# A change to a kernel

A Trainium2 kernel in raw Bass. Each change is traced through the code before it is run; then its result is given, and at the end why.

## The inputs

From the reference program:

~~~python
D_MODEL = 1024
BATCH = 1
SEQ = 256
DEPTH = 2
GRID_W = 64
CTX_LEN = 256
HEAD_DIM = 64
A_Q_HEADS = 8
A_KV_HEADS = 2
B_HEADS = 4
B_KEY_DIM = 128
B_VAL_DIM = 128
HGRN_CHUNK = 32
C_HEADS = 16
NA_ROWS = 8
NA_COLS = 16
D_FF = 2816
CONV_W = 3
ROPE_THETA = 10000.0
Q_BLOCK = 128
EPS = 1e-6
ATTN_SCALE = HEAD_DIM ** -0.5
HGRN_SCALE = B_KEY_DIM ** -0.5
N_EVEN = (DEPTH + 1) // 2
N_ODD = DEPTH // 2
A_Q_W = A_Q_HEADS * HEAD_DIM
A_KV_W = A_KV_HEADS * HEAD_DIM
B_K_W = B_HEADS * B_KEY_DIM
B_V_W = B_HEADS * B_VAL_DIM
EVEN_IN_W = A_Q_W + 2 * A_KV_W + 3 * B_K_W + 2 * B_V_W
EVEN_SPLITS = (A_Q_W, A_Q_W + A_KV_W, A_Q_W + 2 * A_KV_W, A_Q_W + 2 * A_KV_W + B_K_W,
               A_Q_W + 2 * A_KV_W + 2 * B_K_W, A_Q_W + 2 * A_KV_W + 3 * B_K_W,
               A_Q_W + 2 * A_KV_W + 3 * B_K_W + B_V_W)
EVEN_OUT_W = A_Q_W + B_V_W
C_W = C_HEADS * HEAD_DIM
CHUNK = 64
N_BRANCH = 3
POOL_GROUPS = 4
POOL_GW = 128
POOL_W = POOL_GROUPS * POOL_GW
ML_HEADS = 4
ML_DH = 128
def setup_inputs(seed=0):
    out = dict(first_inputs(seed))
    for name, value in second_inputs(seed + 1).items():
        if name != "x":
            out[name + "_2"] = value
    return out
def setup_inputs(seed=0):
    import zlib
    import numpy as np
    out = dict(_drawn_inputs(seed))
    spreads = {}
    factors = {'even_q_norm': 3.875,
     'even_k_norm': 3.469,
     'odd_rpb': 4.942,
     'ml_b_i_2': 64.0,
     'moe_b_router_2': 6.178,
     'ml_norm_g_2': 3.133}
    for name, (base, spread) in spreads.items():
        noise = np.random.default_rng([zlib.crc32(name.encode()), seed]).standard_normal(out[name].shape)
        drawn = base * np.exp(spread * noise) if base else spread * noise
        out[name] = __import__('jax').numpy.asarray(drawn.astype(out[name].dtype))
    for name, factor in factors.items():
        out[name] = (out[name] * factor).astype(out[name].dtype)
    return out
~~~

## The kernel

This version passes the check below. Parts that the changes do not touch are left out, as marked.

~~~python
import numpy as np
import concourse.bass as bass
from concourse import mybir
from contextlib import ExitStack
P = 128
D, T, TC = 1024, 256, 512
KT = D // P
DEPTH = 2
A_HEADS, A_KV, DH = 8, 2, 64
B_HEADS, DK = 4, 128
C_HEADS = 16
GRID_W, NA_ROWS, NA_COLS = 64, 8, 16
# ... lines 13 to 18 left out
NEG = -1e30
CAP = 96
NSLOT, SLOT = 4, 2048
DOWN_W, EDOWN_W = FT // 2 * P, ET // 2 * P
LEVELS = (0, 1, 2, 4, 8, 16, 32, 64)
# ... lines 24 to 33 left out
def columns(parts):
    at, out = 0, {}
    for name, width in parts:
        out[name] = at
        at += width
# ... lines 39 to 45 stand in the diff
                 + [(f"n{i}_{l}", KT) for l in range(DEPTH) for i in range(4)]
                 + [("q_norm", 1), ("k_norm", 1), ("out_norm", 1)]
# ... lines 48 to 54 left out
def build(nc, dram, out):
    f32, u8, u32 = mybir.dt.float32, mybir.dt.uint8, mybir.dt.uint32
    ALU, ACT, AX = mybir.AluOpType, mybir.ActivationFunctionType, mybir.AxisListType
    base = {}
    units = {}
    at = 0
    for name, n, _ in STAGES:
        base[name], units[name] = at, n
# ... lines 63 to 66 left out
    with ctx:
        def sb(name, shape, dt=f32):
            return ctx.enter_context(nc.sbuf_tensor(name, shape, dt))
        sems = {}
        def S(name):
            if name not in sems:
                sems[name] = ctx.enter_context(nc.semaphore(name))
            return sems[name]
        ring = sb("ring", [P, NSLOT, SLOT])
        X = sb("X", [P, KT, TC])
        H = sb("H", [P, KT, TC])
        Y = sb("Y", [P, KT, TC])
        MIX = sb("MIX", [P, KT, TC])
        PROJ = sb("PROJ", [P, 12288])
        VT = sb("VT", [P, 2560])
        SC = sb("SC", [P, 2048])
        PR = sb("PR", [P, 2, TC])
        PTB = sb("PTB", [P, 2, TC])
# ... lines 85 to 98 stand in the diff
        rt = sb("rt", [P, 2, 72])
        rsel = sb("rsel", [P, 2, 2, N_EXPERTS])
        widx = sb("widx", [P, 2, 8], u32)
# ... lines 102 to 104 left out
        B = [ctx.enter_context(nc.psum_tensor(f"bank{i}", [P, 512], f32)) for i in range(8)]
        def C(name, width):
            return cst[:, CONSTS[name]:CONSTS[name] + width]
        def W(name, width):
            return par[:, PARAMS[name]:PARAMS[name] + width]
        ident, mean_d, mean_dk, mean_dh = C("ident", P), C("mean_d", P), C("mean_dk", P), C("mean_dh", P)
        ones = C("ones", P)
        eps = C("eps", 1)
        nsel = C("nsel", 12)
        def flat(ap):
            return ap.rearrange("p a b -> p (a b)")
        slot_full = [S(f"slot{i}_full") for i in range(NSLOT)]
        unit_done = S("unit_done")
        lin_free = S("lin_free")
# ... lines 119 to 125 left out
        tile_base, tb = {}, 0
# ... lines 127 to 139 left out
        def proj0(i):
            return PROJ[:, i * TC:(i + 1) * TC]
# ... lines 142 to 145 left out
        BI = VT[:, 512:2560].rearrange("p (k n) -> p k n", n=512)
# ... lines 147 to 150 left out
        ATT, ATT_OUT = [], []
# ... lines 152 to 176 left out
        att_of = [[u for u in range(len(ATT)) if ATT[u][0] == l] for l in range(4)]
# ... lines 178 to 185 left out
        def fox_bias(h, qt):
            return X[:, h, T:TC] if qt else MIX[:, h // 2, T + (h % 2) * P:T + (h % 2 + 1) * P]
# ... lines 188 to 194 stand in the diff
        def mod_bank(n):
            return B[4 + 2 * (n % 2) if n < MOD_A else 4][:, 0:2 * P]
# ... lines 197 to 212 left out
        def mix_ml(h):
            return MIX[:, h, 0:T]
        def mix_fox(h):
# ... lines 216 to 232 stand in the diff
        WD = flat(Y[0:N_EXPERTS, 0:4, :])
        HTOK = flat(MIX[:, 0:4, :]).rearrange("p (j d) -> p j d", d=D)
        XG = flat(MIX[:, 4:6, :])[:, 0:KT * CAP].rearrange("p (k n) -> p k n", n=CAP)
# ... lines 236 to 238 left out
        SELW = Y[:, 5, 0:2 * CAP].rearrange("p (j n) -> p j n", n=CAP)
# ... lines 240 to 246 left out
        def _(sp):
            sp.dma_start(fst[:, :], dram["first"]).then_inc(S("first_in"), 16)
# ... lines 249 to 263 left out
            for name, n, w in STAGES:
                src = dram[name]
# ... lines 266 to 292 left out
        def _(pe):
# ... lines 294 to 441 left out
            def gqa_step(i):
                if i < 6:
# ... lines 444 to 446 left out
                    pe.matmul(B[4 + 2 * (i % 2)][:, 0:TC], mean_dh, MIX[:, i, :], start=True, stop=True).then_inc(S("gqa_ms"), 1)
                if i >= 1:
                    pe.wait_ge(S("gqa_n"), i)
                    if i >= 3:
# ... lines 451 to 499 stand in the diff
                    for k in range(KT):
                        if lo == 0:
# ... lines 502 to 510 left out
            def mlstm(l):
# ... lines 512 to 530 left out
                def sums(h):
                    pe.wait_ge(S("ml_p"), ML_HEADS * l + h + 1)
                    if h >= 2:
                        pe.wait_ge(S("ml_h"), ML_HEADS * l + h - 1)
                    b = ml_bank("nd", h)
                    for col, left in ((0, lambda j: V2[:, j, h * P:(h + 1) * P]), (T, lambda j: ones)):
                        pe.matmul(b[:, col:col + T], left(0), MP[:, h, 0:T], start=True, stop=False)
                        mm = pe.matmul(b[:, col + P:col + T], left(1), MP[:, h, T:T + P], start=False, stop=True)
                    mm.then_inc(S("ml_nd"), 1)
# ... lines 540 to 671 left out
            u0, t0 = base["proj0"], tile_base["proj0"]
# ... lines 673 to 677 left out
                tm_unit(u0 + 11 + j, t0 + 22 + 4 * j, 4)
            pe.wait_ge(S("gqa_rot"), 6)
# ... lines 680 to 687 stand in the diff
            norm(1, TC)
            norm(2, TC)
# ... lines 690 to 737 left out
        def _(act):
# ... lines 739 to 752 left out
            def copy_out(name, tile, unit, dst, src_cols, func=ACT.Copy, scale=1.0):
                act.wait_ge(unit_done, base[name] + unit + 1)
                act.activation(dst, B[(tile_base[name] + tile) % 4][:, 0:src_cols], func, scale=scale).then_inc(lin_free, 1)
# ... lines 756 to 765 left out
            def conv_ffn(l, width):
# ... lines 767 to 769 left out
                def pair(j, it):
                    act.wait_ge(unit_done, it * NSLOT + (u0 + j + 1))
                    act.wait_ge(S("ffn_hid"), it * NSLOT + (l * FT + j + 1))
                    for t in range(2):
                        col = lambda w: cw[:, bass.ds(it * (4 * NSLOT) + 4 * (t * FT + j) + w, 1)]
                        mm = act.activation(CONV[:, j % 2, t, 0:width], B[(t0 + 2 * j + t) % 4][:, 0:width], ACT.Identity,
                                            bias=col(3), scale=col(1))
# ... lines 777 to 797 left out
            def attention(l):
                us = att_of[l]
                n0 = us[0]
                def exps(u):
# ... lines 802 to 805 left out
                    src = score_bank(l, u)[:, 0:nk] if l == 0 else biased(l, u, nk)
                    act.activation(prob(l, u)[:, 0:nk], src, ACT.Exp, bias=stat[:, u % 4:u % 4 + 1], scale=1.0 if l == 0 else -1.0,
                                   accum_out=stat[:, 4 + u % 4:5 + u % 4]).then_inc(S("att_exp"), 1)
                def turned(u):
# ... lines 810 to 813 left out
                    act.activation(PTB[:, u % 2, 0:nk], turn_bank(l, u)[:, 0:nk], ACT.Copy).then_inc(S("att_ptc"), 1)
                n, late = len(us) // 2, turn_lag(l)
                for i in range(n + late):
                    if i < n:
                        exps(us[2 * i])
                        exps(us[2 * i + 1])
# ... lines 820 to 826 stand in the diff
                    if i >= late:
# ... lines 828 to 836 left out
            def gqa_step(i):
                if i < 6:
                    act.wait_ge(lin_free, tile_base["proj0"] + i + 1 + 4)
                    act.activation(MIX[:, i, :], proj0(i), ACT.Square).then_inc(S("gqa_sq"), 1)
                if i >= 1:
                    act.wait_ge(S("gqa_ms"), i)
# ... lines 843 to 890 stand in the diff
                step(act.activation(rows[0:12, 1, :], B[5][0:12, T:TC], ACT.Abs, bias=W(f"b_f{l}", 1)[0:12]))
                step(act.activation(rows[0:12, 1, :], rows[0:12, 1, :], ACT.Exp, scale=-1.0))
                act.activation(rows[0:12, 1, :], rows[0:12, 1, :], ACT.Ln, bias=1.0).then_inc(S("ml_ln"), 1)
                act.wait_ge(S("ml_bm"), l + 1)
                act.activation(rows[0:4, 2, :], rows[0:4, 2, :], ACT.Exp, scale=-1.0).then_inc(S("ml_rows"), 1)
            def mlstm(l):
                def weights(h):
                    act.wait_ge(S("ml_w"), ML_HEADS * l + h + 1)
                    act.activation(MW[:, h, :], MW[:, h, :], ACT.Exp).then_inc(S("ml_e"), 1)
                def square(h):
                    act.wait_ge(S("ml_h"), ML_HEADS * l + h + 1)
                    act.activation(MW[:, h, 0:T], MH[:, h, :], ACT.Square).then_inc(S("ml_sq"), 1)
                def rms(h):
                    act.wait_ge(S("ml_ms"), ML_HEADS * l + h + 1)
                    act.activation(MP[:, h, 0:T], ml_bank("bc", h)[:, 0:T], ACT.Sqrt, bias=eps).then_inc(S("ml_rt"), 1)
# ... lines 906 to 933 left out
            act.activation(cs[:, :, 0:2], fst[:, 0:2 * KT].rearrange("p (k s) -> p k s", s=2), ACT.Silu).then_inc(S("cs_ready"), 1)
# ... lines 935 to 941 left out
            act.wait_ge(S("consts_in"), 16)
# ... lines 943 to 960 stand in the diff
            root(1, TC)
# ... lines 962 to 1063 left out
        def _(dve):
# ... lines 1065 to 1107 left out
            def attention(l):
                us = att_of[l]
                def maxima(u):
# ... lines 1111 to 1116 left out
                    else:
# ... lines 1118 to 1121 left out
                        ins = dve.tensor_tensor_reduce(biased(l, u, nk), s, added, -1.0, 3e38, ALU.add, ALU.min, top)
# ... lines 1123 to 1149 left out
            def gqa_prep():
                step(dve.tensor_scalar(qw[:, :], W("q_norm", 1), float(DH) ** -0.5, None, ALU.mult))
                tmp = SC[:, 0:T]
                for i in range(7):
                    if i < 6:
# ... lines 1155 to 1157 left out
                        dve.scalar_tensor_tensor(out=proj0(i), in0=proj0(i), scalar=qw[:, 0:1] if i < 4 else W("k_norm", 1),
                                                 in1=r, op0=ALU.mult, op1=ALU.mult).then_inc(S("gqa_n"), 1)
                    if i >= 1:
                        lat = proj0(i - 1)[:, 0:T]
                        dve.wait_ge(S("gqa_sw"), i)
                        step(dve.tensor_tensor(tmp, B[5 + 2 * ((i - 1) % 2)][:, 0:T], C("sin", T), ALU.mult))
# ... lines 1164 to 1261 stand in the diff
                cw = W(f"conv{l}", 2 * FT * 4)
                seqs = width // T
                def pair(j, it):
                    dve.wait_ge(S("conv_c"), it * NSLOT + (l * FT + j + 1))
                    for w, dst, src in ((0, slice(1, T), slice(0, T - 1)), (2, slice(0, T - 1), slice(1, T))):
                        for t in range(2):
# ... lines 1268 to 1270 left out
                            ins = dve.scalar_tensor_tensor(out=o, in0=u, scalar=col, in1=o, op0=ALU.mult, op1=ALU.add)
                        if w == 0:
                            ins.then_inc(S("conv_l"), 1)
                            dve.wait_ge(S("conv_l"), it * NSLOT + (l * FT + j + 1))
                    ins.then_inc(S("conv_d"), 1)
# ... lines 1276 to 1281 left out
            def causal_conv(l):
                w = W(f"ml_conv{l}", 32)
                for i in range(8):
                    dve.wait_ge(S("ml_c"), 8 * l + i + 1)
                    u = B[(tile_base[f"tproj{l}"] + 4 + i) % 4]
                    for s in range(1, 4):
                        o = P2[:, 4 + i, s:T]
                        ins = dve.scalar_tensor_tensor(out=o, in0=u[:, 0:T - s], scalar=w[:, 4 * i + 3 - s:4 * i + 4 - s], in1=o,
# ... lines 1290 to 1293 left out
            def gate_rows(l):
                dve.wait_ge(S("ml_ln"), l + 1)
                z, soft, bsum, a, m = (rows[0:12, 2, :], rows[0:12, 1, :], rows[0:12, 3, :], rows[0:4, 4, :], rows[0:4, 5, :])
# ... lines 1297 to 1306 left out
                    dve.tensor_tensor(fox_bias(h, 0), s[:, 0:P], C("causal_add", 2 * P)[:, P:], ALU.add)
                    dve.tensor_tensor(fox_bias(h, 1), s[:, 0:T], C("causal_add", 2 * P), ALU.add).then_inc(S("fox_dm"), 1)
# ... lines 1309 to 1319 left out
                def products(h):
                    dve.wait_ge(S("ml_e"), ML_HEADS * l + h + 1)
                    dve.tensor_tensor(MW[:, h, 0:P], MW[:, h, 0:P], C("causal_mul", P), ALU.mult)
                    step(dve.tensor_tensor(MW[:, h, T:T + P], MW[:, h, T:T + P], C("causal_mul", P), ALU.mult))
                    dve.wait_ge(S("ml_s"), ML_HEADS * l + h + 1)
                    dve.scalar_tensor_tensor(out=MP[:, h, :], in0=ml_bank("s", h)[:, 0:T + P], scalar=float(DK) ** -0.5, in1=MW[:, h, :],
                                             op0=ALU.mult, op1=ALU.mult).then_inc(S("ml_p"), 1)
# ... lines 1327 to 1394 left out
            def router():
                dve.wait_ge(S("rt_mm"), 1)
                for j in range(2):
# ... lines 1398 to 1402 left out
                    dve.tensor_tensor(r[:, 18:19], r[:, 9:10], r[:, 8:9], ALU.subtract).then_inc(S("rt_d"), 1)
                for j in range(2):
# ... lines 1405 to 1414 left out
                    dve.tensor_tensor(r[:, 48:56], r[:, 32:40], r[:, 40:48], ALU.add).then_inc(S("rt_w"), 1)
                dve.wait_ge(S("rt_t"), 1)
                step(dve.tensor_copy(wrow[:, :], B[6][0:N_EXPERTS, 0:T]))
# ... lines 1418 to 1426 stand in the diff
            mod_factors(0, 0, 1)
            modulate(0, 0, TC)
            gqa_prep()
# ... lines 1430 to 1437 stand in the diff
            conv_ffn(0, TC)
            gate(3, 3, TC)
# ... lines 1440 to 1470 left out
            def select(slot, weight):
                for j in range(2):
                    dve.tensor_scalar(SEL[:, j, :], C("iota", CAP), rt[:, j, slot], None, ALU.is_equal)
                    ins = dve.tensor_scalar(SELW[:, j, :], C("iota", CAP), rt[:, j, slot], rt[:, j, weight], ALU.is_equal, ALU.mult)
# ... lines 1475 to 1500 left out
        def _(pool):
# ... lines 1502 to 1506 left out
            def conv_ffn(l, width):
                t0 = tile_base[f"up{l}"]
                def pair(j, it):
                    pool.wait_ge(lin_free, it * (2 * NSLOT) + (t0 + 2 * j + 2 + 4))
                    pool.tensor_tensor(PROJ[:, bass.ds(it * (NSLOT * width) + j * width, width)], CONV[:, j % 2, 0, 0:width],
                                       CONV[:, j % 2, 1, 0:width], ALU.mult).then_inc(S("ffn_hid"), 1)
# ... lines 1513 to 1518 left out
            def window_means(l):
                pool.wait_ge(lin_free, tile_base[f"tproj{l}"] + 4 + 4)
                for g, w in enumerate(POOL_WINDOWS):
                    src, s, n = P2[:, g, :], 1, 0
                    while s < w:
                        dst = PSC[:, n % 2, :]
                        pool.tensor_copy(dst[:, 0:s], src[:, 0:s])
                        step(pool.tensor_tensor(dst[:, s:T], src[:, s:T], src[:, 0:T - s], ALU.add))
                        src, s, n = dst, 2 * s, n + 1
                    step(pool.tensor_tensor(PSC[:, 2, :], src, C("rcount", 4 * T)[:, g * T:(g + 1) * T], ALU.mult))
# ... lines 1529 to 1537 stand in the diff
            for v in range(2, 2 * C_HEADS):
                if v >= 4:
                    pool.wait_ge(S("att_m"), att_of[1][0] + v - 3)
                pool.dma_start(bias_slot(v), dram["bias"][v]).then_inc(S(f"bias{v % 4}_in"), 16)
# ... lines 1542 to 1547 left out
def constants():
    c = np.zeros((P, CONSTS["_end"]), np.float32)
    def put(name, a):
        c[0:a.shape[0], CONSTS[name]:CONSTS[name] + a.shape[1]] = a
# ... lines 1552 to 1564 left out
    freq = np.float32(10000.0) ** (-np.arange(n_freq, dtype=np.float32) / np.float32(n_freq))
    ang = np.concatenate([(t // GRID_W)[None, :].astype(np.float32) * freq[:, None],
# ... lines 1567 to 1573 stand in the diff
    put("rcount", np.broadcast_to(np.concatenate([1.0 / np.minimum(t + 1, w) for w in POOL_WINDOWS])[None, :], (P, 4 * T)))
# ... lines 1575 to 1589 stand in the diff
    out = {}
    def tiles(w, n=2 * P):
        k, cols = w.shape
        return np.ascontiguousarray(w.reshape(k // P, P, cols // n, n).transpose(2, 1, 0, 3)).reshape(cols // n, P, -1)
    def paired(a, b):
        k, cols = a.shape
# ... lines 1596 to 1599 left out
    def down(w):
        k, cols = w.shape
        h = k // P // 2
        return np.ascontiguousarray(w.reshape(2, h, P, cols // P, P).transpose(3, 0, 2, 1, 4)).reshape(2 * cols // P, P, h * P)
    w = f["even_w_in"][0]
# ... lines 1605 to 1611 stand in the diff
    out["mod_a"], out["mod_b"] = mods[0:MOD_A], mods[MOD_A:]
    for l in range(DEPTH):
# ... lines 1614 to 1631 left out
    def put(name, a):
        p[0:a.shape[0], PARAMS[name]:PARAMS[name] + a.shape[1]] = a
    def cols(v):
        return v.reshape(-1, P).T
    first = np.zeros((P, FIRST["_end"]), np.float32)
# ... lines 1637 to 1670 left out
    bias = np.full((C_HEADS, T, T), NEG, np.float32)
# ... lines 1672 to 1681 left out
    dram = {n: nc.dram_tensor("in_" + n, a.shape, mybir.dt.from_np(a.dtype), kind="ExternalInput").ap() for n, a in arrays.items()}
# ... lines 1683 to 1687 left out
~~~

## The check

Each version is built for the chip and then run in the instruction-level simulator with its race detector on. The run must end, and the outputs must be finite and agree with the reference within bounds. A version can fail by a data race, a semaphore race, a deadlock, NaN or inf, wrong values, a read of memory that it has not written, or a refusal by the build. The simulator fills memory that was never written with NaN and refuses most reads of bytes that still belong to an earlier tile. The race detector takes semaphore waits and drains, with what follows from them, as order. Queue order serves between TensorE's matmuls and transposes, except in the row-tile case below; on another engine it does not order a compute instruction's write after an earlier compute instruction's read, whatever the distance. It also counts as data races, when nothing orders them, two engines on one PSUM bank and 32-partition quadrant, reads included; two matmuls from different row tiles of one tiling mode into one bank and quadrant; and two Pool instructions in which different Q7 cores both read or both write the same 16 partitions, the cores being counted from each operand's start partition. A wait on an engine's compute instruction covers its earlier compute instructions. Most reads of SBUF or PSUM bytes last written under another tensor's name are refused, padding included.

## Change 1, to the kernel above

~~~diff
--- before.py
+++ after.py
@@ -39,7 +39,7 @@
     out["_end"] = at
     return out
 CONSTS = columns([("ident", P), ("mean_d", P), ("mean_dk", P), ("mean_dh", P), ("ones", P), ("swap", P),
-                  ("cos", T), ("sin", T), ("reset", TC), ("causal_add", 2 * P), ("causal_mul", P), ("nsel", 12),
+                  ("cos", T), ("sin", T), ("causal_add", 2 * P), ("causal_mul", P), ("nsel", 12),
                   ("rcount", 4 * T), ("ones_row", T), ("iota", CAP), ("eps", 1)])
 FIRST = columns([("c", KT * 2), ("sel", 2)])
 PARAMS = columns([(f"b_mod{l}", 48) for l in range(DEPTH)]
@@ -85,14 +85,14 @@
         RT = sb("RT", [P, TC])
         cst = sb("cst", [P, CONSTS["_end"]])
         par = sb("par", [P, PARAMS["_end"]])
-        lmask = sb("lmask", [P, 2 * len(LEVELS) * P], u8)
+        lmask = sb("lmask", [P, 6 * 32], u8)
         MOD = sb("MOD", [P, DEPTH, 48, 2])
         AB = sb("AB", [P, 4, KT, 2])
         fst = sb("fst", [P, FIRST["_end"]])
         cs = MIX[:, 6, 0:32 * KT].rearrange("p (k c) -> p k c", c=32)
         stat = sb("stat", [P, 16])
-        DEC = sb("DEC", [P, 16])
-        ST = sb("ST", [P, B_HEADS, P])
+        DEC = sb("DEC", [P, 2, B_HEADS, 4])
+        SCB = sb("SCB", [P, 4 * B_HEADS, 32])
         rows = sb("rows", [16, 6, T])
         qw = sb("qw", [P, 1])
         acol = sb("acol", [P, 2, ML_HEADS])
@@ -188,7 +188,7 @@
         def prob(l, u):
             if u % 4 < 2:
                 return PR[:, u % 4, :]
-            return H[:, 2 + u % 4, :] if l == 0 else Y[:, u % 4 - 2, :]
+            return MIX[:, 2 + u % 4, :] if l == 0 else Y[:, u % 4 - 2, :]
         def biased(l, u, nk):
             return SC[:, (u % 4) * TC:(u % 4) * TC + nk] if l == 1 else H[:, 4 + u % 4, T:T + nk]
         MROW = MIX[:, 7, :].rearrange("p (s t) -> p s t", s=2)
@@ -216,17 +216,30 @@
             return MIX[:, 4 + h, T:TC]
         def mix_pool(g):
             return MIX[:, 4 + g, 0:T]
-        HK = Y[:, 0:4, :]
-        HB = Y[:, 4:8, :]
-        HX = [H[:, 0:4, :], H[:, 4:8, :], MIX[:, 4:8, :]]
-        HSOFT = [HX[0], PROJ[:, 0:4 * TC].rearrange("p (h t) -> p h t", t=TC)]
+        HA = [H[:, 4:8, :], H[:, 0:4, :]]
+        HC = [Y[:, 0:4, :], Y[:, 4:8, :]]
         GRT = [RT[:, :], SC[:, TC:2 * TC]]
-        HKT = HB
         SCv = SC[:, :].rearrange("p (h t) -> p h t", t=TC)
         HQ = PROJ[:, 6 * TC:10 * TC].rearrange("p (h t) -> p h t", t=TC)
-        HZ = [PROJ[:, (10 + 4 * d) * TC:(14 + 4 * d) * TC].rearrange("p (h t) -> p h t", t=TC) for d in range(2)]
+        HZ = [PROJ[:, (14 - 4 * d) * TC:(18 - 4 * d) * TC].rearrange("p (h t) -> p h t", t=TC) for d in range(2)]
         HG = PROJ[:, 18 * TC:22 * TC].rearrange("p (h t) -> p h t", t=TC)
         ORDER = [(2, 3, 0, 1), (3, 2, 1, 0)]
+        HST = flat(Y[:, 0:6, :]).rearrange("p (n v) -> p n v", v=P)
+        HALF = B_HEADS * TC
+        def crossed(buf, at, width, m):
+            return bass.AP(buf, at, [[KT * TC, P], [2 * m, width // (2 * m)], [HALF + m, 2], [1, m]])
+        def later(ap, d, m):
+            return ap.rearrange("p (n s m) -> p n s m", s=2, m=m)[:, :, 1 - d, :]
+        def block_decay(h, m, for_queries):
+            if for_queries:
+                at, step = 10 * TC + 2 * m - 1, HALF - m
+            else:
+                at, step = 14 * TC + 2 * m - 1, -HALF - m
+            return bass.AP(PROJ, at + h * TC, [[24 * TC, P], [2 * m, TC // (2 * m)], [step, 2], [0, m]])
+        def hg_tail_bank(n):
+            return B[(0, 1, 6, 7)[n % 4]]
+        def carried(d, h):
+            return HZ[d][:, h, 0:3 * P].rearrange("p (c t) -> p c t", t=P)
         CONV = SC[:, :].rearrange("p (b s t) -> p b s t", b=2, s=2)
         def hid(width):
             return lambda i: PROJ[:, bass.ds(i * width, width)] if not isinstance(i, int) else PROJ[:, i * width:(i + 1) * width]
@@ -451,49 +464,98 @@
                         pe.wait_ge(S("gqa_rot"), i - 2)
                     pe.matmul(B[5 + 2 * ((i - 1) % 2)][:, 0:T], C("swap", P), proj0(i - 1)[:, 0:T], start=True, stop=True)\
                       .then_inc(S("gqa_sw"), 1)
-            def hgrn(d):
-                nl = len(LEVELS)
-                for i in range(nl):
-                    if i == 0:
-                        pe.wait_ge(S("hg_k"), d + 1)
-                        pe.wait_ge(S("hg_q"), 1)
-                    else:
-                        pe.wait_ge(S("hg_x"), d * (nl - 1) + i)
-                    for h in range(B_HEADS):
-                        n = d * nl * B_HEADS + i * B_HEADS + h
-                        if i > 0:
-                            pe.wait_ge(S("hg_cp"), n - B_HEADS + 1)
-                        for c in range(4):
-                            cols = slice(c * P, (c + 1) * P)
-                            a, b = (HK[:, h, cols], HQ[:, h, cols]) if i == 0 else (HX[i % 3][:, h, cols],) * 2
-                            mm = pe.matmul(B[h][:, cols], a, b, start=True, stop=True)
-                        mm.then_inc(S("hg_mm"), 1)
+            def hgrn_near(i):
                 for h in range(B_HEADS):
-                    pe.wait_ge(S("hg_cp"), (d * nl + nl - 1) * B_HEADS + h + 1)
+                    if i >= 2:
+                        pe.wait_ge(S("hg_x"), (i - 2) * B_HEADS + h + 1)
+                    elif i == 1:
+                        pe.wait_ge(S("hg_a"), 2 * h + 2)
+                    if i >= 2 and h == 0:
+                        pe.wait_ge(S("hg_cp"), i - 1)
                     for c in range(4):
-                        pe.matmul(B[4 + h][:, c * P:(c + 1) * P], BI[:, c, h * P:(h + 1) * P], SCv[:, h, c * P:(c + 1) * P],
-                                  start=d == 0 and c == 0, stop=False, skip_group_check=True)
-                pe.wait_ge(S("hg_kt"), d + 1)
+                        for d in range(2):
+                            for b in range(4):
+                                at = c * P + 32 * b
+                                out = B[i % 2][32 * b:32 * b + 32, (4 * h + c) * 32:(4 * h + c + 1) * 32]
+                                if i == 0:
+                                    mm = pe.matmul(out, HC[d][:, h, at:at + 32], HQ[:, h, at:at + 32], start=d == 0, stop=d == 1)
+                                else:
+                                    mm = pe.matmul(later(out, d, LEVELS[i]), HC[d][:, h, at:at + 32],
+                                                   later(HA[d][:, h, at:at + 32], d, LEVELS[i]), start=True, stop=True)
+                    mm.then_inc(S("hg_mm"), 1)
+            def hgrn_far(i):
                 for h in range(B_HEADS):
+                    pe.wait_ge(S("hg_x"), (i - 2) * B_HEADS + h + 1)
                     for c in range(4):
-                        mm = pe.transpose(B[h][:, c * P:(c + 1) * P], HX[1][:, h, c * P:(c + 1) * P], ident)
-                    mm.then_inc(S("hg_ktt"), 1)
-                for i, c in enumerate(ORDER[d]):
-                    for h in range(B_HEADS):
-                        if i > 0:
-                            pe.wait_ge(S("hg_s"), d * 3 * B_HEADS + (i - 1) * B_HEADS + h + 1)
-                            mm = pe.matmul(B[4 + h][:, c * P:(c + 1) * P], ST[:, h, :], HX[0][:, h, c * P:(c + 1) * P],
-                                           start=False, stop=d == 1 and i == 3, skip_group_check=True)
-                        if i < 3:
-                            pe.wait_ge(S("hg_ktc"), d * B_HEADS + h + 1)
-                            mm = pe.matmul(B[h][:, 0:P], HKT[:, h, c * P:(c + 1) * P], BI[:, c, h * P:(h + 1) * P],
-                                           start=True, stop=True)
-                            mm.then_inc(S("hg_u"), 1)
-                mm.then_inc(S("hg_done"), 1)
+                        at = c * P
+                        if i == 6:
+                            for b in range(4):
+                                d, s, t = b % 2, 32 * b, 32 * (b ^ 1)
+                                mm = pe.matmul(B[2 + h][s:s + 32, at + t:at + t + 32], HC[d][:, h, at + s:at + s + 32],
+                                               HA[d][:, h, at + t:at + t + 32], start=True, stop=True)
+                        else:
+                            for d in range(2):
+                                s, t = 64 * d, 64 * (1 - d)
+                                mm = pe.matmul(B[2 + h][s:s + 64, at + t:at + t + 64], HC[d][:, h, at + s:at + s + 64],
+                                               HA[d][:, h, at + t:at + t + 64], start=True, stop=True)
+                    mm.then_inc(S("hg_mm"), 1)
+            def hgrn_tail():
+                for h in range(B_HEADS):
+                    pe.wait_ge(S("hg_x"), 6 * B_HEADS + h + 1)
+                    if h == 0:
+                        pe.wait_ge(S("hg_cp"), 6)
+                    for d in range(2):
+                        n = 2 * h + d
+                        if n >= 4:
+                            pe.wait_ge(S("hg_ktc"), n - 3)
+                        for i in range(3):
+                            c = ORDER[d][i]
+                            mm = pe.transpose(hg_tail_bank(n)[:, i * P:(i + 1) * P], HC[d][:, h, c * P:(c + 1) * P], ident)
+                        mm.then_inc(S("hg_ktt"), 1)
+                def updates(i):
+                    for n in range(2 * B_HEADS):
+                        h, d = n // 2, n % 2
+                        mm = pe.matmul(B[(0, 6, 0)[i] + n // 4][:, (n % 4) * P:(n % 4 + 1) * P], carried(d, h)[:, i, :],
+                                       BI[:, ORDER[d][i], h * P:(h + 1) * P], start=True, stop=True)
+                        mm.then_inc(S("hg_u"), 1)
+                def states(i, h):
+                    for d in range(2):
+                        c = ORDER[d][i + 1]
+                        mm = pe.matmul(B[2 + h][:, c * P:(c + 1) * P], HST[:, 8 * i + 2 * h + d, :], HA[d][:, h, c * P:(c + 1) * P],
+                                       start=False, stop=i == 2, skip_group_check=True)
+                    return mm
+                pe.wait_ge(S("hg_ktc"), 2 * B_HEADS)
+                updates(0)
+                updates(1)
+                for h in range(B_HEADS):
+                    if h == 0:
+                        pe.wait_ge(S("hg_dg"), 4)
+                    for c in range(4):
+                        pe.matmul(B[2 + h][:, c * P:(c + 1) * P], BI[:, c, h * P:(h + 1) * P], SCv[:, h, c * P:(c + 1) * P],
+                                  start=c == 0, stop=False, skip_group_check=True)
+                pe.wait_ge(S("hg_s1"), 2)
+                updates(2)
+                for h in range(B_HEADS):
+                    states(0, h)
+                for h in range(B_HEADS):
+                    pe.wait_ge(S("hg_s"), 2 * h + 2)
+                    states(1, h)
+                for h in range(B_HEADS):
+                    pe.wait_ge(S("hg_s"), 2 * B_HEADS + 2 * h + 2)
+                    states(2, h).then_inc(S("hg_done"), 1)
             def hgrn_norm():
                 for h in range(B_HEADS):
                     pe.wait_ge(S("hg_sq"), h + 1)
-                    pe.matmul(B[h][:, 0:TC], mean_dk, H[:, h, :], start=True, stop=True).then_inc(S("hg_ms"), 1)
+                    for c in range(4):
+                        mm = pe.matmul(B[6][:, 4 * h + c:4 * h + c + 1], SCv[:, h, c * P:(c + 1) * P], mean_dk[:, 0:1],
+                                       start=True, stop=True)
+                mm.then_inc(S("hg_ms"), 1)
+                pe.wait_ge(S("hg_r"), 1)
+                for h in range(B_HEADS):
+                    for c in range(4):
+                        mm = pe.matmul(hg_tail_bank(h)[:, c * P:(c + 1) * P], stat[:, 4 * h + c:4 * h + c + 1].to_broadcast([P, P]), ident,
+                                       start=True, stop=True)
+                    mm.then_inc(S("hg_rb"), 1)
             def small_gates(l):
                 ws = W(f"w_small{l}", KT * 16).rearrange("p (k n) -> p k n", n=16)
                 for lo, n, col in ((0, 4, 0), (4, 12, T)):
@@ -680,8 +742,11 @@
             pe.wait_ge(lin_free, t0 + 34 + 4)
             attention(0)
             pe.wait_ge(S("att_oc"), pairs_to(0))
-            hgrn(0)
-            hgrn(1)
+            for i in range(6):
+                hgrn_near(i)
+            hgrn_far(6)
+            hgrn_far(7)
+            hgrn_tail()
             hgrn_norm()
             pe.wait_ge(S("hg_mix"), 4)
             wout("wout0", MIX, TC)
@@ -820,7 +885,6 @@
                     if l == 0:
                         for m in mods_at(i)[:1]:
                             mod_row(m)
-                        hgrn_early(2 * i)
                     if l >= 2:
                         for g in gates_at(i):
                             gate_tile(l - 2, g)
@@ -843,48 +907,24 @@
                     if i >= 3:
                         act.wait_ge(S("gqa_n"), i - 2)
                     act.activation(GRT[(i - 1) % 2], B[4 + 2 * ((i - 1) % 2)][:, 0:TC], ACT.Sqrt, bias=eps).then_inc(S("gqa_rt"), 1)
-            def soft_part(d, i):
-                soft = HSOFT[d]
-                if i == 0:
-                    step(act.activation(soft, HZ[d], ACT.Abs))
-                elif i == 1:
-                    step(act.activation(soft, soft, ACT.Exp, scale=-1.0))
-                else:
-                    act.activation(soft, soft, ACT.Ln, bias=1.0).then_inc(S("hg_ln"), 1)
-            def hgrn_keys(d):
-                act.activation(HK, HZ[d], ACT.Sigmoid, scale=-1.0).then_inc(S("hg_k"), 1)
-            def hgrn_early(i):
-                if i == 0:
-                    act.wait_ge(lin_free, tile_base["proj0"] + 34 + 4)
-                    hgrn_keys(0)
-                elif i in (2, 4, 6):
-                    soft_part(0, i // 2 - 1)
-            def hgrn(d):
-                nl = len(LEVELS)
-                if d == 1:
-                    act.wait_ge(S("hg_kt"), d)
-                    hgrn_keys(d)
-                for i in range(1, nl):
-                    act.wait_ge(S("hg_d"), d * (nl - 1) + i)
-                    act.activation(HX[i % 3], HX[i % 3], ACT.Exp).then_inc(S("hg_e"), 1)
-                    if d == 0 and 2 <= i <= 4:
-                        if i == 2:
-                            act.wait_ge(S("att_s"), att_of[0][-1] + 1)
-                        soft_part(1, i - 2)
-                act.wait_ge(S("hg_mm"), (d * nl + 7) * B_HEADS)
-                act.activation(HX[0], HB, ACT.Exp).then_inc(S("hg_e0"), 1)
-                act.wait_ge(S("hg_dk"), d + 1)
-                act.activation(HX[1], HX[1], ACT.Exp).then_inc(S("hg_ek"), 1)
+            def hgrn():
+                act.activation(qw[:, :], eps, ACT.Sqrt)
                 for h in range(B_HEADS):
-                    act.wait_ge(S("hg_ktt"), d * B_HEADS + h + 1)
-                    act.activation(HKT[:, h, :], B[h][:, :], ACT.Copy).then_inc(S("hg_ktc"), 1)
+                    act.wait_ge(S("hg_mm"), 7 * B_HEADS + h + 1)
+                    act.activation(SCv[:, h, :], B[2 + h][:, :], ACT.Copy).then_inc(S("hg_sc"), 1)
+                for n in range(2 * B_HEADS):
+                    act.wait_ge(S("hg_ktt"), n + 1)
+                    act.activation(carried(n % 2, n // 2), hg_tail_bank(n)[:, 0:3 * P].rearrange("p (c t) -> p c t", t=P), ACT.Copy)\
+                       .then_inc(S("hg_ktc"), 1)
+                for j in range(2):
+                    act.wait_ge(S("hg_u"), 4 * j + 4)
+                    act.activation(flat(HST[:, 4 * j:4 * j + 4, :]), B[j][:, :], ACT.Copy).then_inc(S("hg_s1"), 1)
             def hgrn_norm():
-                act.wait_ge(S("hg_done"), 2)
                 for h in range(B_HEADS):
-                    act.activation(H[:, h, :], B[4 + h][:, :], ACT.Square).then_inc(S("hg_sq"), 1)
-                for h in range(B_HEADS):
-                    act.wait_ge(S("hg_ms"), h + 1)
-                    act.activation(SCv[:, h, :], B[h][:, :], ACT.Sqrt, bias=eps).then_inc(S("hg_rt"), 1)
+                    act.wait_ge(S("hg_done"), h + 1)
+                    act.activation(SCv[:, h, :], B[2 + h][:, :], ACT.Square).then_inc(S("hg_sq"), 1)
+                act.wait_ge(S("hg_ms"), 1)
+                act.activation(stat[:, :], B[6][:, 0:16], ACT.Sqrt, bias=eps).then_inc(S("hg_rt"), 1)
             def gate_rows(l):
                 act.wait_ge(S("sg_mm"), l + 1)
                 act.activation(rows[0:4, 0, :], B[5][0:4, 0:T], ACT.Identity, bias=W(f"b_i{l}", 1)[0:4])
@@ -943,18 +983,23 @@
             root(0, TC)
             shift(0, 0, TC, 0)
             for i in range(22):
-                copy_out("proj0", i, i // 2, proj0(i), TC, ACT.Silu if 6 <= i < 10 or i >= 18 else ACT.Copy)
+                if 10 <= i < 18:
+                    act.wait_ge(unit_done, base["proj0"] + i // 2 + 1)
+                    act.activation(flat(Y[:, :, :])[:, ((i - 14) % 8) * TC:((i - 14) % 8 + 1) * TC], B[(tile_base["proj0"] + i) % 4][:, :],
+                                   ACT.Sigmoid, scale=-1.0)
+                    copy_out("proj0", i, i // 2, proj0(i), TC, ACT.Sigmoid)
+                else:
+                    copy_out("proj0", i, i // 2, proj0(i), TC, ACT.Silu if 6 <= i < 10 or i >= 18 else ACT.Copy)
                 if i % 2 == 1 and 2 <= i // 2 < 9:
                     gqa_step(i // 2 - 2)
             for j in range(3):
                 for t in range(4):
                     if j < 2:
-                        copy_out("proj0", 22 + 4 * j + t, 11 + j, BI[:, t, j * T:(j + 1) * T], T)
+                        copy_out("proj0", 22 + 4 * j + t, 11 + j, BI[:, t, j * T:(j + 1) * T], T, scale=float(DK) ** -0.5)
                     else:
                         copy_out("proj0", 22 + 4 * j + t, 11 + j, AV[:, t, :], P)
             attention(0)
-            hgrn(0)
-            hgrn(1)
+            hgrn()
             hgrn_norm()
             to_y("wout0", TC)
             squares(1, Y, TC, lin_free, tile_base["wout0"] + 5, 1)
@@ -1164,98 +1209,67 @@
                         step(dve.tensor_tensor(lat, lat, C("cos", T), ALU.mult))
                         dve.tensor_tensor(lat, lat, tmp, ALU.add).then_inc(S("gqa_rot"), 1)
                         dve.wait_ge(S("gqa_rot"), i)
-            def log_forget(d):
-                dve.memset(SC[:, :], 0.0)
-                dve.wait_ge(S("hg_ln"), d + 1)
-                dve.wait_ge(S("hg_k"), d + 1)
-                step(dve.scalar_tensor_tensor(out=HZ[d], in0=HZ[d], scalar=0.0, in1=HSOFT[d], op0=ALU.min, op1=ALU.subtract))
-            def sums(d, h):
-                o, g = (HB[:, h, :], HZ[d][:, h, :]) if d == 0 else (HB[:, h, ::-1], HZ[d][:, h, ::-1])
-                ins = dve.tensor_tensor_scan(o, C("reset", TC), g, 0.0, ALU.mult, ALU.add)
-                if h == B_HEADS - 1:
-                    step(ins)
             def hgrn_early(i):
-                if i == 3:
-                    dve.wait_ge(lin_free, tile_base["proj0"] + 10 + 4)
-                    dve.tensor_scalar(HQ, HQ, float(DK) ** -0.5, None, ALU.mult).then_inc(S("hg_q"), 1)
-                elif i == 12:
-                    log_forget(0)
-                elif 14 <= i < 14 + B_HEADS:
-                    sums(0, i - 14)
-            def hgrn(d):
-                nl = len(LEVELS)
-                if d == 1:
-                    dve.wait_ge(S("hg_done"), d)
+                if i == 0:
+                    dve.wait_ge(lin_free, tile_base["proj0"] + 34 + 4)
+                elif 4 <= i < 4 + 2 * B_HEADS:
+                    h, d = (i - 4) // 2, i % 2
+                    dve.tensor_tensor(HA[d][:, h, :], HQ[:, h, :], HZ[d][:, h, :], ALU.mult).then_inc(S("hg_a"), 1)
+            def hgrn():
+                def extend(i):
+                    m = LEVELS[i]
                     for h in range(B_HEADS):
-                        sums(d, h)
-                def halves(ap, m):
-                    v = ap.rearrange("p h (n s m) -> p (h n) s m", s=2, m=m)
-                    return v[:, :, 0, :], v[:, :, 1, :]
-                def split(ap, m):
-                    first, second = halves(ap, m)
-                    return (second, first) if d == 0 else (first, second)
-                def differences(i):
-                    m = LEVELS[i]
-                    if i >= 4:
-                        dve.wait_ge(S("hg_mm"), (d * nl + i - 2) * B_HEADS)
-                    bq, bk = split(HB, m)
-                    xq, xk = split(HX[i % 3], m)
-                    edge = bk[:, :, m - 1:m] if d == 0 else bk[:, :, 0:1]
-                    n = B_HEADS * TC // (2 * m)
-                    dve.tensor_tensor(xq, bq, edge.to_broadcast([P, n, m]), ALU.subtract)
-                    dve.tensor_tensor(xk, edge.to_broadcast([P, n, m]), bk, ALU.subtract).then_inc(S("hg_d"), 1)
-                def products(i):
-                    m = LEVELS[i]
-                    dve.wait_ge(S("hg_e"), d * (nl - 1) + i)
-                    xq, xk = split(HX[i % 3], m)
-                    dve.tensor_tensor(xq, xq, split(HQ, m)[0], ALU.mult)
-                    dve.tensor_tensor(xk, xk, split(HK, m)[1], ALU.mult).then_inc(S("hg_x"), 1)
+                        dve.wait_ge(S("hg_mm"), i * B_HEADS + h + 1)
+                        q, k = crossed(H, h * TC, TC, m), crossed(Y, h * TC, TC, m)
+                        dve.tensor_tensor(q, q, block_decay(h, m, True), ALU.mult)
+                        ins = dve.tensor_tensor(k, k, block_decay(h, m, False), ALU.mult)
+                        if i == 7:
+                            ends = [HZ[0][:, h, n - 1::P] for n in (64, 128)]
+                            dve.tensor_tensor(DEC[:, 0, h, :], ends[0], ends[1], ALU.mult)
+                            ends = [HZ[1][:, h, n - 1::P] for n in (64, 128)]
+                            ins = dve.tensor_tensor(DEC[:, 1, h, :], ends[0], ends[1], ALU.mult)
+                        ins.then_inc(S("hg_x"), 1)
+                    if i < 7:
+                        dve.wait_ge(S("hg_x"), i * B_HEADS)
+                        f = PROJ[:, 10 * TC:18 * TC].rearrange("p (n m) -> p n m", m=2 * m)
+                        step(dve.tensor_tensor(f[:, :, 2 * m - 1], f[:, :, 2 * m - 1], f[:, :, m - 1], ALU.mult))
                 def take(i):
-                    for h in range(B_HEADS):
-                        n = (d * nl + i) * B_HEADS + h
-                        dve.wait_ge(S("hg_mm"), n + 1)
-                        mask = lmask[:, (d * nl + i) * P:(d * nl + i + 1) * P].unsqueeze(1).to_broadcast([P, 4, P])
-                        dve.copy_predicated(SCv[:, h, :].rearrange("p (c t) -> p c t", t=P), mask,
-                                            B[h][:, :].rearrange("p (c t) -> p c t", t=P)).then_inc(S("hg_cp"), 1)
-                dve.wait_ge(S("hg_k"), d + 1)
-                for i in range(1, nl + 2):
-                    if i < nl:
-                        differences(i)
-                    if 2 <= i <= nl:
-                        products(i - 1)
-                    if i >= 2:
-                        take(i - 2)
-                dve.wait_ge(S("hg_e0"), d + 1)
-                last = P - 1 if d == 0 else 0
-                ends = HX[0].rearrange("p h (c t) -> p (h c) t", t=P)[:, :, last]
-                step(dve.tensor_copy(DEC[:, :], ends))
-                dve.tensor_tensor(HX[0], HX[0], HQ, ALU.mult)
-                b = HB.rearrange("p h (c t) -> p (h c) t", t=P)
-                dve.tensor_tensor(HX[1].rearrange("p h (c t) -> p (h c) t", t=P), b[:, :, last:last + 1].to_broadcast([P, 16, P]),
-                                  b, ALU.subtract).then_inc(S("hg_dk"), 1)
-                dve.wait_ge(S("hg_ek"), d + 1)
-                dve.tensor_tensor(HX[1], HX[1], HK, ALU.mult).then_inc(S("hg_kt"), 1)
-                for i in range(3):
-                    for h in range(B_HEADS):
-                        dve.wait_ge(S("hg_u"), d * 12 + i * B_HEADS + h + 1)
-                        if i == 0:
-                            ins = dve.tensor_copy(ST[:, h, :], B[h][:, 0:P])
-                        else:
-                            c = ORDER[d][i]
-                            if h == 0:
-                                dve.wait_ge(S("hg_s"), d * 12 + i * B_HEADS)
-                            ins = dve.scalar_tensor_tensor(out=ST[:, h, :], in0=ST[:, h, :], scalar=DEC[:, 4 * h + c:4 * h + c + 1],
-                                                           in1=B[h][:, 0:P], op0=ALU.mult, op1=ALU.add)
-                        ins.then_inc(S("hg_s"), 1)
-                if d == 0:
-                    log_forget(1)
+                    dve.wait_ge(S("hg_mm"), i * B_HEADS + B_HEADS)
+                    src = B[i % 2][:, :].rearrange("p (c t) -> p c t", t=32)
+                    if i == 0:
+                        ins = dve.tensor_copy(SCB[:, :, :], src)
+                    else:
+                        mask = lmask[:, 32 * i:32 * i + 32].unsqueeze(1).to_broadcast([P, 4 * B_HEADS, 32])
+                        ins = dve.copy_predicated(SCB[:, :, :], mask, src)
+                    ins.then_inc(S("hg_cp"), 1)
+                take(0)
+                for i in range(1, 8):
+                    extend(i)
+                    if i < 6:
+                        take(i)
+                for i in range(1, 3):
+                    if i == 1:
+                        dve.wait_ge(S("hg_s1"), 2)
+                    for n in range(2 * B_HEADS):
+                        h, d = n // 2, n % 2
+                        c = ORDER[d][i]
+                        if i == 2:
+                            dve.wait_ge(S("hg_s"), n + 1)
+                        dve.wait_ge(S("hg_u"), 8 * i + 4 * (n // 4) + 4)
+                        dve.scalar_tensor_tensor(out=HST[:, 8 * i + n, :], in0=HST[:, 8 * (i - 1) + n, :], scalar=DEC[:, d, h, c:c + 1],
+                                                 in1=B[(0, 6, 0)[i] + n // 4][:, (n % 4) * P:(n % 4 + 1) * P], op0=ALU.mult, op1=ALU.add)\
+                           .then_inc(S("hg_s"), 1)
             def hgrn_norm():
                 for h in range(B_HEADS):
-                    dve.wait_ge(S("hg_rt"), h + 1)
-                    step(dve.reciprocal(SCv[:, h, :], SCv[:, h, :]))
-                    step(dve.scalar_tensor_tensor(out=MIX[:, 4 + h, :], in0=B[4 + h][:, :], scalar=W("out_norm", 1),
-                                                  in1=SCv[:, h, :], op0=ALU.mult, op1=ALU.mult))
-                    dve.tensor_tensor(MIX[:, 4 + h, :], MIX[:, 4 + h, :], HG[:, h, :], ALU.mult).then_inc(S("hg_mix"), 1)
+                    dve.wait_ge(S("hg_done"), h + 1)
+                    ins = dve.scalar_tensor_tensor(out=MIX[:, 4 + h, :], in0=B[2 + h][:, :], scalar=W("out_norm", 1),
+                                                   in1=HG[:, h, :], op0=ALU.mult, op1=ALU.mult)
+                step(ins)
+                dve.wait_ge(S("hg_rt"), 1)
+                dve.reciprocal(stat[:, :], stat[:, :]).then_inc(S("hg_r"), 1)
+                for h in range(B_HEADS):
+                    dve.wait_ge(S("hg_rb"), h + 1)
+                    dve.tensor_tensor(MIX[:, 4 + h, :], MIX[:, 4 + h, :], hg_tail_bank(h)[:, :], ALU.mult).then_inc(S("hg_mix"), 1)
             def conv_ffn(l, width):
                 name = f"up{l}"
                 t0 = tile_base[name]
@@ -1418,9 +1432,10 @@
                 dve.tensor_tensor(WD.rearrange("p (e t) -> p e t", t=T), wrow[:, :].unsqueeze(1).to_broadcast([N_EXPERTS, N_EXPERTS, T]),
                                   ident[0:N_EXPERTS, 0:N_EXPERTS].unsqueeze(2).to_broadcast([N_EXPERTS, N_EXPERTS, T]),
                                   ALU.mult).then_inc(S("rt_wr"), 1)
+            dve.memset(B[5][:, T:TC], 0.0)
             dve.memset(cs[:, :, :], 0.0).then_inc(S("cs_ready"), 1)
             dve.wait_ge(S("masks_in"), 16)
-            step(dve.tensor_copy(lmask[:, :], SC[:, :]))
+            step(dve.tensor_copy(lmask[:, :], SC[:, 0:6 * 32]))
             dve.wait_ge(S("consts_in"), 16)
             dve.wait_ge(S("params_in"), 16)
             mod_vectors(0, MOD_A)
@@ -1430,8 +1445,7 @@
             attention(0)
             mod_vectors(MOD_A, 48)
             mod_factors(0, 1, 4)
-            hgrn(0)
-            hgrn(1)
+            hgrn()
             hgrn_norm()
             gate(1, 1, TC)
             modulate(2, 2, TC)
@@ -1529,9 +1543,15 @@
                     step(pool.tensor_tensor(P2[:, g, :], PSC[:, 2, :], P2[:, g, :], ALU.subtract))
                     pool.sem_inc(S("pool_d"), 1)
             pool.sem_inc(S("ffn_hid"), 2)
-            pool.dma_start(SC[:, :], dram["level_masks"]).then_inc(S("masks_in"), 16)
+            pool.dma_start(SC[:, 0:6 * 32], dram["level_masks"]).then_inc(S("masks_in"), 16)
             for v in range(2):
                 pool.dma_start(bias_slot(v), dram["bias"][v]).then_inc(S(f"bias{v % 4}_in"), 16)
+            pool.wait_ge(S("hg_cp"), 6)
+            pool.wait_ge(S("hg_sc"), B_HEADS)
+            for b in range(4):
+                rows_of = slice(32 * b, 32 * b + 32)
+                pool.tensor_copy(SC[rows_of, :].rearrange("p (c t) -> p c t", t=P)[:, :, 32 * b:32 * b + 32], SCB[rows_of, :, :])\
+                    .then_inc(S("hg_dg"), 1)
             residual(1, TC)
             conv_ffn(0, TC)
             residual(3, TC)
@@ -1567,7 +1587,6 @@
                           (t % GRID_W)[None, :].astype(np.float32) * freq[:, None]]).astype(np.float32)
     put("cos", np.cos(ang)[i % half])
     put("sin", np.sin(ang)[i % half])
-    put("reset", np.broadcast_to((np.arange(TC) % P != 0).astype(np.float32), (P, TC)))
     put("causal_add", np.concatenate([np.zeros((P, P)), np.where(i[None, :] <= i[:, None], 0.0, NEG)], axis=1))
     put("causal_mul", (i[:, None] <= i[None, :]).astype(np.float32))
     put("nsel", -np.eye(12))
@@ -1575,15 +1594,10 @@
     put("ones_row", np.ones((P, T)))
     put("iota", np.broadcast_to(np.arange(CAP)[None, :], (P, CAP)))
     put("eps", np.full((P, 1), EPS))
-    m = np.zeros((P, 2, len(LEVELS), P), np.float32)
-    for n, b in enumerate(LEVELS):
-        if b == 0:
-            m[:, :, n, :] = np.eye(P)[:, None, :]
-        else:
-            same = i[:, None] // (2 * b) == i[None, :] // (2 * b)
-            first = (i // b) % 2 == 0
-            m[:, 0, n, :] = same & first[:, None] & ~first[None, :]
-            m[:, 1, n, :] = same & ~first[:, None] & first[None, :]
+    m = np.zeros((P, 6, 32), np.float32)
+    s, t = i[:, None] % 32, np.arange(32)[None, :]
+    for n, b in enumerate(LEVELS[0:6]):
+        m[:, n, :] = s == t if b == 0 else (s // (2 * b) == t // (2 * b)) & (s // b != t // b)
     return c, m.reshape(P, -1)
 def layout(x):
     f = {k: np.asarray(v) for k, v in x.items()}
@@ -1605,7 +1619,7 @@
     aq, ak, av, bq, bf, bb, bi, bg = (w[:, a:b] for a, b in ((0, 512), (512, 640), (640, 768), (768, 1280), (1280, 1792),
                                                             (1792, 2304), (2304, 2816), (2816, 3328)))
     kk = [ak[:, 0:DH], ak[:, 0:DH], ak[:, DH:], ak[:, DH:]]
-    out["proj0"] = tiles(np.concatenate([aq, *kk, bq, bf, bb, bg, bi, av, av], axis=1))
+    out["proj0"] = tiles(np.concatenate([aq, *kk, bq, bb, bf, bg, bi, av, av], axis=1))
     out["proj1"] = tiles(f["odd_w_qkv"][0])
     out["wout0"], out["wout1"] = tiles(f["even_w_out"][0]), tiles(f["odd_w_out"][0])
     mods = np.concatenate([tiles(f["w_mod"][l]) for l in range(DEPTH)])
~~~

### Trace

1. Hunks in order.
- Constants: "reset" dropped; `lmask` becomes [P,192] u8; `DEC` becomes [P,2,4,4]; new `SCB` [P,16,32].
- `prob` for l == 0 moves from H to MIX[4:6].
- New views `HA` (H), `HC` and `HST` (Y), `crossed`, `block_decay`, `hg_tail_bank`, `carried`; HZ[0] moves to PROJ tiles 14..17, HZ[1] to 10..13.
- PE: `hgrn` becomes near/far/tail over banks 0..7, semaphores hg_mm, hg_x, hg_a, hg_cp, hg_ktt, hg_ktc, hg_u, hg_s1, hg_s, hg_dg, hg_done. The norm uses B[6] and tail banks.
- ACT: sigmoids in the proj0 copies, `hgrn`, `hgrn_norm`. DVE: early products, `extend`, `take`, states, norm, a memset of B[5]. Pool: four copies SCB to SC.
- Host: masks, BI scale, column order bb before bf.

2. Key and gate layout. For i = 10 the Y index is (10-14)%8 = 4, so tiles 10..13 fill Y[4:8] = HC[1], and 14..17 fill Y[0:4] = HC[0]. With `bq, bb, bf`, tiles 10..13 are bb, which is HZ[1]. These agree. The Y sigmoid precedes its `copy_out` on ACT, so PE's `lin_free, t0 + 34 + 4` covers both writes. Any earlier users of Y at proj0 time would stand in lines left out.

3. Does DVE overwrite H while proj0 still reads it? `hgrn_early` waits `lin_free ... + 34 + 4` at i == 0, then writes HA at i = 4..11 (h = 0..3, both d). All proj0 tiles have been evacuated by then. The l == 0 probabilities have left H[4:6], and MIX[4:6] held gqa squares, whose PE reads ACT has waited for through `gqa_ms`. The call site of `hgrn_early` is left out; the old code used i = 3, 12 and 14..17 there.

4. Strides of `extend`. HALF = 2048. Queries with s=0 start in H[0:4] = HA[1], first half; s=1 adds 2048+m, HA[0], later half. Decays: s=0 is 10·512+2m-1 (HZ[1], end of second half); s=1 is 14·512+m-1 (HZ[0], end of first half). Keys: 14·512+2m-1, then 10·512+m-1. All four are the wanted block totals. There are three free dims, n·2·m = 512. The fold waits `hg_x >= 4i` before changing f, and `step` follows it.

5. Near levels. `near(1)` waits hg_a = 2h+2. `near(2)` waits hg_x = h+1 and hg_cp = 1 before rewriting B[0]; `near(5)` waits hg_x = 12+h+1 and hg_cp = 4. `extend(1)` waits hg_mm = 4+h+1, so the old operands have been consumed. Level 0 starts d=0 and accumulates d=1 on the same quadrant and columns, and no start on that quadrant falls between. Other levels write each column once. K is 128 everywhere, so there is only one row tile. Masks for m = 1..16 cover every off-diagonal entry of a 32-block.

6. Far levels leave the 32×32 diagonal blocks of B[2+h] unwritten, and ACT copies the whole bank. Is anything there never written? B[2] and B[3] held proj0 tiles, B[4] the full-width gqa mean, B[5] the swap in 0:T; columns T:TC get the new `dve.memset(B[5][:, T:TC], 0.0)`. Pool then replaces the diagonals after hg_cp 6 and hg_sc 4, in disjoint partition sets, and PE waits hg_dg 4. That gap is filled.

7. Tail. Banks 0, 1, 6, 7: hg_cp 6 frees 0 and 1; n = 4 waits hg_ktc 1. `carried` overwrites HZ[d][h] only after hg_x 24+h+1, whose increment follows the DEC reads of that head. `updates(0)` uses B[0], B[1] after hg_ktc 8; ACT copies at hg_u 4 and 8. `updates(2)` reuses those banks after hg_s1 2. DVE waits hg_u 12, 16, then 20, 24, so each bank's four writes are complete before its first read. HST has 24 slots = Y[0:6], and the keys there have already been transposed.

8. State sums. `start=c==0` clears the bank's bits; c = 1..3 find them clear and overwrite, then `states` accumulates. The PSUM page of the Trainium skill describes exactly this idiom. The last `states(2, h)` raises hg_done to h+1.

9. Norm: who reads B[2+h] after hg_done? ACT: `act.wait_ge(S("hg_done"), h + 1)`, then `act.activation(SCv[:, h, :], B[2 + h][:, :], ACT.Square)`. DVE: `dve.wait_ge(S("hg_done"), h + 1)`, then `scalar_tensor_tensor(out=MIX[:, 4 + h, :], in0=B[2 + h][:, :], ...)`. Both are full 128-partition reads of one bank, released by the same value.

10. Does anything else order that pair? DVE's last earlier wait on ACT's work is hg_s1 2, and ACT raises that before its Square. DVE first meets the norm's ACT work at `hg_rt`, after all four of its own reads. ACT's later waits are hg_done and hg_ms; hg_ms comes from PE, which waited hg_sq, not DVE. For h = 0, hg_done = 1 releases both; the same holds for h = 1..3. The removed code had DVE wait `hg_rt, h + 1`, downstream of every Square, and that wait went with the block. The PSUM page states that ScalarE-read against VectorE-read in one bank and quadrant is a collision; the check counts reads too.

11. Remaining norm. B[6] is written by PE after hg_sq, beyond DVE's state reads. The `stat` reciprocal waits hg_rt, and PE reads stat after hg_r. DVE reads the tail banks after hg_rb. The dummy `qw` Sqrt follows DVE's last use, by way of attention. These are ordered.

12. Ranking. Layout, decays, bank reuse and states hold on the printed lines, with some Y and attention users left out. The unordered ACT and DVE reads of B[2]..B[5] are present on every schedule, since no semaphore path joins them. The forecast is a data race on a PSUM bank in `hgrn_norm`.

Verdict before the run: it fails with a data race (chance of passing: 7 in 100).

### Result

The version failed with a data race.

~~~text
PsumBankConflict: PSUM bank conflict (core 0): Activation READ(bank2) and the earlier DVE READ(bank2) both use PSUM bank 2, partitions 0-31, and nothing orders them: the earlier instruction is DVE instruction #270 and engine Activation is only synchronized with DVE instructions through #263.
Prior Instruction I-10498 : DVE TensorScalarPtr wait:S[hg_done]>=1 out=[dt.float32@MIX_set+2048:[[4096, 128], [1, 512]]] in=[dt.float32@bank2_set:[[512, 128], [1, 512]], dt.float32@par_set+162:[[1991, 128], [1, 1]], dt.float32@PROJ_set+9216:[[12288, 128], [1, 512]]] op0=AluOpType.mult reverse0=False op1=AluOpType.mult reverse1=False apply_transpose=False is_tensor_scalar_addr=False is_scalar_tensor_tensor=True is_tensor_tensor_scan=False negate_second_output=False 
Current Instruction I-8235 : ACT Activation wait:S[hg_done]>=1 out=[dt.float32@SC_set:[[2048, 128], [1, 512]]] in=[dt.float32@bank2_set:[[512, 128], [1, 512]], 0, 1, 0] func=ActivationFunctionType.Square  update:S[hg_sq]++1
~~~

## Trying a fix

Steps 9 and 10 found this fault. `hg_done` at 1 releases DVE #270, the `scalar_tensor_tensor` read of bank2, and the ACT Square into SC; Activation knows DVE only through #263. Each head needs one read ordered behind the other, and `hg_sq` already marks every Square's end.

~~~diff
--- before.py
+++ after.py
@@ -1262,5 +1262,5 @@
             def hgrn_norm():
                 for h in range(B_HEADS):
-                    dve.wait_ge(S("hg_done"), h + 1)
+                    dve.wait_ge(S("hg_sq"), h + 1)
                     ins = dve.scalar_tensor_tensor(out=MIX[:, 4 + h, :], in0=B[2 + h][:, :], scalar=W("out_norm", 1),
                                                    in1=HG[:, h, :], op0=ALU.mult, op1=ALU.mult)
~~~

Square h raises `hg_sq` to h + 1 after its own wait on `hg_done`, so DVE's read follows both PE's last matmul and ACT's read, for banks 2 to 5. No count changes, and the Squares wait on nothing that DVE does in the norm, so no cycle arises. The remaining risk is a fault in the values or in a later stage that the stop at bank 2 hid, with parts of attention and the later stages not printed. Chance of passing: 83 in 100.

The patched version passed the check.

The run confirms that waiting on `hg_sq` orders the two reads of each bank from 2 to 5 and that no further fault shows in the simulator; the patched version was not run on a chip. The patch cures the fault. It gives up the overlap of head h's Square with DVE's product for that head, while DVE may still work on head h during the Square of head h+1. No other printed place needs the same mending.

## Why change 1 failed

Two engines on one PSUM bank and 32-partition quadrant need an order, reads against reads included; the check and the PSUM page of the Trainium skill both say so. Before the change DVE waited `hg_rt, h + 1` ahead of its bank read, and ACT raised `hg_rt` only after all four of its Squares. On a chip both reads start from one increment; that page reports `PSUM_COLLISION` and wrong data for overlapping ScalarE and VectorE reads, so a chip would be harmed when they overlap.

The trace in hindsight. Steps 9 and 10 decided it, and they hold. One detail of step 1 is false: it lists the BI scale under the host, but the diff puts it in ACT's proj0 copies, as `scale=float(DK) ** -0.5` in `copy_out`; the forecast does not rest on it. The pass of the patched version, with one wait altered, bears out in the simulator the places that the trace closed: the strides of `extend`, the memset of B[5], the tail banks, the state sums and the remaining norm. Steps 2 and 3 rested partly on left-out lines, any earlier users of Y and the call site of `hgrn_early`; the pass found no fault there. The trace named no second fault.

To carry over. When a change moves a PSUM read ahead of a wait that used to follow another engine's read of the same bank and quadrant, check that some wait before the moved read still follows that other read, directly or through a third engine, or that the other read is ordered after the moved one. One producer's increment that releases two reading engines does not by itself order them.
